# Gated linear attention block, then differential attention block, with adaptive modulation

A Trainium2 kernel in raw Bass, and a series of changes to it. Each change is traced through the code, then its result is given.

The kernel runs a gated linear attention layer with 4 heads and then a differential attention layer with 8 heads over 4 tiles of 128 tokens with 2048 features. Weights stream in 36 chunks of 512 columns, each as 8 row pairs, through the four-slot ring `raw`; ScalarE writes the high part `w_hi`, GpSimd the remainder `w_lo`, and TensorE multiplies both into PSUM banks. During the first 16 of these chunks TensorE also accumulates modulation sums for later use in `bank[7]`, which VectorE takes into `mod` chunk by chunk. VectorE empties the banks, forms gates, decays and norms, while ScalarE evaluates exponentials, logarithms and squares. Hand-written semaphores order everything: each engine waits for counts that grow with the chunk or head index, and it also waits for its own earlier instructions where it reuses a buffer.

## The inputs

The reference program's inputs, by name, type and shape:

~~~text
x: float32 [1, 256, 2048]
c: float32 [1, 2048]
ctx: float32 [1, 256, 2048]
c_ctx: float32 [2048]
norm_w: float32 [2, 2048]
ada_w: float32 [2, 2048, 6144]
ada_b: float32 [2, 6144]
gla_w_in: float32 [1, 2048, 6144]
gla_gate_a1: float32 [1, 2, 2048, 16]
gla_gate_a2: float32 [1, 2, 16, 1024]
gla_gate_b: float32 [1, 2, 1024]
gla_gn_w: float32 [1, 512]
gla_w_out: float32 [1, 2048, 2048]
diff_w_in: float32 [1, 2048, 8192]
diff_qn_w: float32 [1, 2, 128]
diff_kn_w: float32 [1, 2, 128]
diff_lam: float32 [1, 4, 128]
diff_subln_w: float32 [1, 256]
diff_w_out: float32 [1, 2048, 2048]
~~~

## The kernel

This version passes the check below. Parts that the changes do not touch are left out, as marked.

~~~python
import math
from contextlib import ExitStack
import numpy as np
import concourse.bass as bass
from concourse import mybir
F32 = mybir.dt.float32
F32R = mybir.dt.float32r
I32 = mybir.dt.int32
ACT = mybir.ActivationFunctionType
ALU = mybir.AluOpType
AX = mybir.AxisListType
P = 128
D = 2048
NT = 4
TOK = NT * P
X0, X1, C0, C1 = range(NT)
NK = D // P
CW = 512
PAIRS = NK // 2
RING = 4
EPS = 1e-6
GRID_W = 64
ROPE_BASE = 10000.0
G_HEADS, G_DK, G_DV, G_RANK = 4, 256, 512, 16
G_NORM = 16.0
HALF = 64
A_HEADS, A_D, A_DV = 8, 128, 256
LAMBDA_INIT = 0.8 - 0.6 * math.exp(-0.3)
OUT0 = 3 * G_HEADS
DIFF = OUT0 + 4
OUT1 = DIFF + 2 * A_HEADS
CHUNKS = OUT1 + 4
STARTUP = 8
V_C, V_CCTX, V_NORM, V_GATEB, V_GN, V_LAM, V_SUB, V_ROWS = 0, 16, 32, 64, 80, 84, 88, 90
class Steps:
    def __init__(self, eng, sem):
        self.eng, self.sem, self.base, self.n = eng, sem, 0, 0
    def step(self, ins):
        ins.then_inc(self.sem, 1)
        self.n += 1
    def wait(self):
        self.eng.wait_ge(self.sem, self.base + self.n)
    def enter(self, i, per):
        self.start, self.per = self.base + self.n, per
        self.base, self.n = i * per + self.start, 0
    def leave(self, rounds):
        assert self.n == self.per, f"{self.n} steps in a round, not {self.per}"
        self.base, self.n = self.start + rounds * self.per, 0
def build(nc, io, out):
    with ExitStack() as ctx:
        def sb(name, shape, dt=F32):
            return ctx.enter_context(nc.sbuf_tensor(name, shape, dt))
        def sem(name):
            return ctx.enter_context(nc.semaphore(name))
# ... lines 55 to 79 left out
        lam = sb("lam", [P, 8])
        def view(at, *shape):
            n = int(np.prod(shape))
            v = work[:, at:at + n]
            if len(shape) == 1:
                return v
            names = "abcd"[:len(shape)]
            kw = {names[i]: shape[i] for i in range(1, len(shape))}
            return v.rearrange(f"p ({' '.join(names)}) -> p {' '.join(names)}", **kw)
# ... lines 89 to 132 left out
        bank = [ctx.enter_context(nc.psum_tensor(f"bank{i}", [P, CW], F32)) for i in range(8)]
# ... lines 134 to 194 left out
        def _(sp):
# ... lines 196 to 204 left out
            ):
                sp.dma_start(dst, src).then_inc(vec_in, 16)
            for dst, src in ((ident[:], io["ident"]), (mask1[:], io["mask1"]), (mask2[:], io["mask2"])):
                sp.dma_start(dst, src).then_inc(const_in, 16)
            sp.sem_inc(w_split, RING)
            sp.sem_inc(pair_done, RING)
            sp.sem_inc(ada_used, 2)
            aw0 = io["ada_w"][0].rearrange("(k p) n -> p k n", p=P)
            aw1 = io["ada_w"][1].rearrange("(k p) n -> p k n", p=P)
            def startup_chunk(a, first):
                for p in range(PAIRS):
                    if not (first and p < RING):
                        sp.wait_ge(ada0_used, a * PAIRS + (p - RING + 1))
                    sp.dma_start(raw[:, p % RING], aw0[:, 2 * p:2 * p + 2, bass.ds(a * CW, CW)])\
                        .then_inc(raw_in[p % RING], 16)
            startup_chunk(0, True)
            for t in range(NT):
                src = io["x"][0] if t < C0 else io["ctx"][0]
                sp.dma_start(u[:, t, :], src[(t % 2) * P:(t % 2 + 1) * P, :]).then_inc(x_in, 16)
            for dr in range(2):
                sp.dma_start(a1_raw[:, :, dr * G_RANK:(dr + 1) * G_RANK],
                             io["gla_gate_a1"][0, dr].rearrange("(k p) r -> p k r", p=P)).then_inc(a1_in, 16)
            with sp.Fori(1, STARTUP) as a:
                startup_chunk(a, False)
            sp.wait_ge(ada0_used, STARTUP * PAIRS)
            def load_pair(c, p, parts):
                moves = parts(p)
                sp.wait_ge(w_split, c * PAIRS + (p + 1))
                for dst, src in moves:
                    sp.dma_start(dst, src).then_inc(raw_in[p % RING], 16)
            def side_by_side(w, first, second):
                n = CW // 2
                def parts(p):
                    slot = raw[:, p % RING]
                    return [(slot[:, :, n:CW], w[:, 2 * p:2 * p + 2, bass.ds(second, n)]),
                            (slot[:, :, 0:n], w[:, 2 * p:2 * p + 2, bass.ds(first, n)])]
                return parts
            def one_range(w, first):
                def parts(p):
                    return [(raw[:, p % RING, j], w[:, 2 * p + j, bass.ds(first, CW)]) for j in range(2)]
                return parts
            def load_chunk(c, parts, following, ada_from=None):
                for p in range(PAIRS):
                    if p < RING:
                        load_pair(c, p + RING, parts)
                    elif following is not None:
                        load_pair(c + 1, p - RING, following)
                    if ada_from is not None:
                        for k in (2 * p, 2 * p + 1):
                            sp.wait_ge(ada_used, c * NK + (k + 1))
                            sp.dma_start(ada_w[:, k % 2], ada_from[0][:, k, bass.ds(ada_from[1], CW)])\
                                .then_inc(ada_in[k % 2], 16)
            wg = io["gla_w_in"][0].rearrange("(k p) n -> p k n", p=P)
            wo = io["gla_w_out"][0].rearrange("(k p) n -> p k n", p=P)
            wd = io["diff_w_in"][0].rearrange("(k p) n -> p k n", p=P)
            w1 = io["diff_w_out"][0].rearrange("(k p) n -> p k n", p=P)
            key0, val0, gate0 = 1024, 2048, 4096
            def q_and_k(h):
                return side_by_side(wg, h * G_DK, h * G_DK + key0)
            def gla_head(h, following):
                sp.wait_ge(logit_ok, h * 4)
                for dr in range(2):
                    sp.dma_start(a2[32 * dr:32 * dr + G_RANK, :],
                                 io["gla_gate_a2"][0, dr][:, bass.ds(h * G_DK, G_DK)]).then_inc(a2_in, 16)
                c = h * 3
                v, g = one_range(wg, h * G_DV + val0), one_range(wg, h * G_DV + gate0)
                load_chunk(c, q_and_k(h), v, (aw0, h * CW + 2 * D))
                load_chunk(c + 1, v, g, (aw1, h * CW))
                load_chunk(c + 2, g, following, (aw1, h * CW + D))
            def out0(j, following):
                load_chunk(j + OUT0, one_range(wo, j * CW), following, (aw1, j * CW + 2 * D))
            def k_and_v(h):
                return side_by_side(wd, h * A_DV + D, h * A_DV + 2 * D)
            def attention_head(h, following):
                c = h * 2 + DIFF
                q_and_g = side_by_side(wd, h * A_DV, h * A_DV + 3 * D)
                load_chunk(c, k_and_v(h), q_and_g)
                load_chunk(c + 1, q_and_g, following)
            for p in range(RING):
                load_pair(0, p, q_and_k(0))
            with sp.Fori(0, G_HEADS - 1) as h:
                gla_head(h, q_and_k(h + 1))
            gla_head(G_HEADS - 1, one_range(wo, 0))
            with sp.Fori(0, 3) as j:
                out0(j, one_range(wo, (j + 1) * CW))
            out0(3, k_and_v(0))
            with sp.Fori(0, A_HEADS - 1) as h:
                attention_head(h, k_and_v(h + 1))
            attention_head(A_HEADS - 1, one_range(w1, 0))
            with sp.Fori(0, 3) as j:
                load_chunk(j + OUT1, one_range(w1, j * CW), one_range(w1, (j + 1) * CW))
            load_chunk(CHUNKS - 1, one_range(w1, 3 * CW), None)
        @block.gpsimd
        def _(pool):
            pool.memset(ones[:], 1.0).then_inc(const_in, 1)
            pool.memset(d1m[:], 0.0).then_inc(const_in, 1)
            pool.memset(d2m[:], 0.0).then_inc(const_in, 1)
            with pool.Fori(0, CHUNKS) as c:
                for p in range(PAIRS):
                    pool.wait_ge(w_hi_ok, c * PAIRS + (p + 1))
                    pool.tensor_tensor(w_lo[:, p % RING], raw[:, p % RING], w_hi[:, p % RING].bitcast(F32),
                                       ALU.subtract).then_inc(w_split, 1)
        CONSTS = 3 * 16 + 3
        @block.scalar
        def _(act):
            st = Steps(act, act_step)
            def split(c, p):
                act.wait_ge(raw_in[p % RING], c * 64 + (16 * 2 * STARTUP + 32 * (p // RING + 1)))
                act.wait_ge(pair_done, c * PAIRS + (p + 1))
                act.activation(w_hi[:, p % RING], raw[:, p % RING], ACT.Copy).then_inc(w_hi_ok, 1)
            def splits(c, ps):
                for p in ps:
                    split(c, p)
            def rsqrt(n, width):
                act.wait_ge(mean_ok, n)
                st.step(act.activation(stat[:, 3, 0:width], stat[:, 1, 0:width], ACT.Ln))
                st.wait()
                act.activation(stat[:, 2, 0:width], stat[:, 3, 0:width], ACT.Exp, scale=-0.5).then_inc(rs_ok, 1)
            def row_squares():
                for t in range(NT):
                    act.activation(xn[:, t, :], u[:, t, :], ACT.Square, accum_out=stat[:, 0, t:t + 1])\
                        .then_inc(sq_ok, 1)
            def high_parts(stage, src, c):
                n = NT if stage < 3 else 2
                for k in range(NK):
                    if k >= 4 and k % 2 == 0 and k < 12:
                        split(c, k // 2 + 2)
                    act.wait_ge(hf_ok, stage * NK + k + 1)
                    act.activation(hi[:, k, 0:n * P], src[:, k % 2, 0:n * P], ACT.Copy).then_inc(hi_ok, 1)
            act.wait_ge(cols_ok, 1)
            for m in range(2):
# ... lines 336 to 358 left out
            def gla_head(h, first):
                c = h * 3
                if not first:
                    splits(c, range(4, 8))
                splits(c + 1, range(0, 2))
                act.wait_ge(logit_out, h * 4 + 4)
                st.step(act.activation(ln_t, bcum, ACT.Abs))
                st.wait()
                st.step(act.activation(ln_t, ln_t, ACT.Exp, scale=-1.0))
                st.wait()
                act.activation(ln_t, ln_t, ACT.Ln, bias=1.0).then_inc(ln_ok, 1)
                splits(c + 1, range(2, 5))
                decays(h, 0)
                splits(c + 1, range(5, 8))
                decays(h, 1)
                splits(c + 2, range(0, 4))
                decays(h, 2)
                splits(c + 2, range(4, 6))
                decays(h, 3)
                splits(c + 2, range(6, 8))
                splits(c + 3, range(0, 4))
                for t in range(NT):
                    if t == NT - 1:
                        act.wait_ge(pair_done, c * PAIRS + (3 * PAIRS + RING))
                    else:
                        act.wait_ge(acc_ok, c * 3 + (6 + t + 1))
                    act.activation(silu_g[:, t], bank[t][:], ACT.Silu).then_inc(freed[t], 1)
                for t in range(NT):
                    act.wait_ge(o_out, h * 4 + (t + 1))
                    if t > 0:
                        act.wait_ge(sq_ok, h * NT + (NT + t))
                    act.activation(o_sq, o_sb[:, t], ACT.Square, accum_out=stat[:, 0, t:t + 1])\
                        .then_inc(sq_ok, 1)
                rsqrt(h + 2, NT)
            n0 = st.n
            gla_head(0, True)
            per = st.n - n0
            with act.Fori(1, G_HEADS) as h:
                st.enter(h - 1, per)
                gla_head(h, False)
                st.leave(G_HEADS - 1)
            def load_residual(j):
                act.wait_ge(x1_ok, j * NT)
                for t in range(NT):
                    src = io["x"][0] if t < C0 else io["ctx"][0]
                    act.dma_start(xres[:, t], src[(t % 2) * P:(t % 2 + 1) * P, bass.ds(j * CW, CW)])\
                        .then_inc(xres_in, 16)
            act.wait_ge(u_ok, NT * G_HEADS)
            load_residual(0)
            high_parts(1, hfu, OUT0)
            with act.Fori(1, 4) as j:
                splits(j + OUT0, range(4))
                load_residual(j)
# ... lines 412 to 417 left out
            def softmax(h):
                for i in range(4):
                    act.wait_ge(max_ok, h * 4 + (i + 1))
                    act.activation(probs[:, i // 2, i % 2], bank[4 + i][:], ACT.Exp, bias=smx[:, 0, i:i + 1],
                                   scale=A_D ** -0.5, accum_out=smx[:, 1, i:i + 1]).then_inc(p_ok, 1)
            BATCH = G_HEADS + 2
            def attention_head(h, before):
# ... lines 425 to 439 left out
                rsqrt(h * 3 + (BATCH + 2), 4)
            act.wait_ge(acts_ok, 3 * NK)
            for i, name in enumerate(("cos", "sin", "cos", "sin")):
                act.dma_start(rope[:, i], io[name].rearrange("(t p) n -> p t n", p=P)).then_inc(rows_in, 16)
# ... lines 444 to 456 left out
            def store(j):
                act.wait_ge(y_ok, j * 2 + 2)
                for t in range(2):
                    act.dma_start(out[0][t * P:(t + 1) * P, bass.ds(j * CW, CW)], yrow[:, t]).then_inc(y_out, 16)
            with act.Fori(1, 4) as j:
                splits(j + OUT1, range(4))
                store(j - 1)
                splits(j + OUT1, range(4, 8))
            store(3)
            act.wait_ge(y_out, 4 * 2 * 16)
        @block.tensor
        def _(pe):
            def modulation_tile(w, k, first):
                for n in range(4):
                    last = pe.matmul(bank[7][:, 2 * n:2 * n + 2], w[:, n * P:(n + 1) * P], silu_c[:, k, :],
                                     start=(k == 0 and n == 0), stop=(k == NK - 1), skip_group_check=True)
                return last
            def background(c, k):
                pe.wait_ge(ada_in[k % 2], c * (8 * 16) + 16 * (k // 2 + 1))
                if k == 0:
                    pe.wait_ge(ada_taken, c + STARTUP)
                modulation_tile(ada_w[:, k % 2], k, c).then_inc(ada_used, 1)
            def project(c, frees, rows_stationary, tiles=NT, ada=None, before=None, after=None):
                for p in range(PAIRS):
# ... lines 481 to 483 left out
                    for j in range(2):
# ... lines 485 to 500 left out
                        if ada is not None:
                            background(ada, k)
                    if after is not None:
                        after(p)
            def transpose_tile(stage, src, k, n=NT):
                if k >= 3:
                    pe.wait_ge(hf_ok, stage * NK + k - 2)
                for t in range(n):
                    last = pe.transpose(bank[4 + k % 3][:, t * P:(t + 1) * P], src[:, t, k * P:(k + 1) * P], ident[:])
                last.then_inc(xt_ok, 1)
            def transposing(stage, src, n=NT):
                def before(p):
                    for k in range(0 if p == 0 else 2 * p + 2, min(2 * p + 4, NK)):
                        transpose_tile(stage, src, k, n)
                    pe.wait_ge(acts_ok, stage * NK + 2 * p + 2)
                return before
            pe.wait_ge(vec_in, 16 * 8)
            pe.wait_ge(const_in, CONSTS)
            pe.transpose(bank[4][:, 0:V_ROWS], vec1[0:V_ROWS, :], ident[0:V_ROWS, 0:V_ROWS]).then_inc(cols_t, 1)
            pe.transpose(bank[5][:, 0:96], vec2[0:96, :], ident[0:96, 0:96]).then_inc(cols_t, 1)
            pe.wait_ge(lam_pr_ok, 1)
            pe.matmul(bank[4][:, 0:2], ones[:], lam_pr, start=True, stop=True).then_inc(lam_t, 1)
            pe.wait_ge(silu_ok, 2)
            def startup_chunk(a):
                for p in range(PAIRS):
                    pe.wait_ge(raw_in[p % RING], a * 32 + 16 * (p // RING + 1))
                    for k in (2 * p, 2 * p + 1):
                        if k == 0:
                            pe.wait_ge(ada_taken, a)
                        last = modulation_tile(raw[:, p % RING, k % 2], k, a)
                    last.then_inc(ada0_used, 1)
            with pe.Fori(0, STARTUP) as a:
                startup_chunk(a)
            def gate_columns():
                pe.wait_ge(a1_ok, 1)
                for t in range(NT):
                    for k in range(NK):
                        x = slice(t * P, (t + 1) * P)
                        for i, (a, b) in enumerate(((hi, a1_lo), (hi, a1_hi), (lo, a1_hi))):
                            last = pe.matmul(bank[4][:, t * 32:(t + 1) * 32], a[:, k, x], b[:, k, :],
                                             start=(k == 0 and i == 0), stop=(k == NK - 1 and i == 2))
                last.then_inc(z_ok, 1)
                pe.wait_ge(z_sb_ok, 1)
                for dr in range(2):
                    for t in range(NT):
                        last = pe.transpose(bank[5 + dr][0:G_RANK, t * P:(t + 1) * P],
                                            z_sb[:, t, dr * G_RANK:(dr + 1) * G_RANK], ident[:])
                    last.then_inc(zt_ok, 1)
                pe.wait_ge(zT_ok, 2)
            def gate_logits(h):
                pe.wait_ge(a2_in, h * 32 + 32)
                for n in range(4):
                    dr = 1 if n < 2 else 0
                    rows = slice(32 * dr, 32 * dr + G_RANK)
                    if n == 3:
                        pe.wait_ge(logit_out, h * 4 + 1)
                    elif n == 0:
                        pe.wait_ge(o_out, h * 4)
                    pe.matmul(bank[4 + n % 3][:], a2[rows, (n % 2) * P:(n % 2 + 1) * P], zT[rows, :],
                              start=True, stop=True).then_inc(logit_ok, 1)
            def score(out_, k_part, q_part, start=False):
                return pe.matmul(out_, k_part, q_part, start=start, stop=True, skip_group_check=True)
            DIAG = {X0: (6, 0), X1: (6, 384), C0: (4, 256), C1: (5, 384)}
            def tok(v, t, n=P, at_=0):
                return v[:, t * P + at_:t * P + at_ + n]
# ... lines 566 to 590 left out
            READ = {X0: ((C0, 0, 0), (C1, 1, 0), (X0, 2, 0), (X1, 2, 256)),
# ... lines 592 to 594 left out
            def head_outputs(h):
                pe.wait_ge(at_ok, h + 1)
                for t in range(NT):
# ... lines 598 to 602 left out
                    last.then_inc(o_ok, 1)
            def gla_head(h, before=None, gates=None):
                c = h * 3
                project(c, lambda t: c, False, ada=c, before=before)
                if gates is not None:
                    gates()
                gate_logits(h)
                project(c + 1, lambda t: c + 1, True, ada=c + 1,
                        after=lambda p: unit_scores(h, {2: 0, 6: 1}[p]) if p in (2, 6) else None)
                project(c + 2, lambda t: c + 2, True, ada=c + 2,
                        after=lambda p: unit_scores(h, {0: 2, 4: 3}[p]) if p in (0, 4) else None)
                head_outputs(h)
            pe.wait_ge(xn_ok, NT)
            gla_head(0, before=transposing(0, xn), gates=gate_columns)
            with pe.Fori(1, G_HEADS) as h:
                gla_head(h)
            def gate_rows(first, batches):
                for i in range(batches):
                    pe.wait_ge(diag_ok, first + i + 1)
                    pe.matmul(bank[5][:], ones[:], diag4.rearrange("p a b -> p (a b)"), start=True, stop=True)\
                        .then_inc(gate_t, 1)
            pe.wait_ge(u_ok, NT * G_HEADS)
            gate_rows(0, 8)
            pe.wait_ge(gate_ok, 8)
            project(OUT0, lambda t: OUT0, True, ada=OUT0, before=transposing(1, u))
            with pe.Fori(OUT0 + 1, DIFF) as c:
                project(c, lambda t: c, True, ada=c)
            def frees(h, second):
                def of(t):
                    return h * 2 + (DIFF + second) if t < 2 else h + DIFF
                return of
            def key_transposes(h):
                pe.wait_ge(k_ok, h + 1)
                for m in range(2):
                    for t in range(NT):
                        last = pe.transpose(bank[4 + m][:, t * P:(t + 1) * P], k_n[:, t, m * P:(m + 1) * P], ident[:])
                    last.then_inc(kt_t, 1)
            def query_transposes(h):
                pe.wait_ge(q_ok, h + 1)
                for m in range(2):
                    for t in range(2):
                        last = pe.transpose(bank[6][:, (2 * m + t) * P:(2 * m + t + 1) * P],
                                            q_t[:, t, m * P:(m + 1) * P], ident[:])
                last.then_inc(qt_t, 1)
            def attention_scores(h):
                pe.wait_ge(qT_ok, h + 1)
                pe.wait_ge(kT_ok, h * 2 + 2)
                for i in range(4):
                    t, m = i // 2, i % 2
                    pe.matmul(bank[4 + i][:], qT[:, m, t * P:(t + 1) * P], kT[:, m, :], start=True, stop=True)\
                        .then_inc(s_ok, 1)
            def weight_transposes(h):
                pe.wait_ge(a_ok, h * 2 + 2)
                for b in range(2):
                    for kt in (2 * b, 2 * b + 1):
                        for t in range(2):
                            at_ = (kt % 2) * 256 + t * P
                            last = pe.transpose(bank[4 + b][:, at_:at_ + P], probs[:, t, 0, kt * P:(kt + 1) * P], ident[:])
                    last.then_inc(at_t, 1)
            def attention_outputs(h):
                pe.wait_ge(aT_ok, h * 2 + 2)
                for t in range(2):
                    for kt in range(NT):
                        last = pe.matmul(bank[6][:, t * A_DV:(t + 1) * A_DV], aT[:, kt, t * P:(t + 1) * P],
                                         kv[:, kt, A_DV:CW], start=(kt == 0), stop=(kt == NT - 1))
                last.then_inc(pv_ok, 1)
            def attention_head(h, before=None, behind=None):
                c = h * 2 + DIFF
                project(c, frees(h, 0), True, before=before,
                        after=None if behind is None else lambda p: behind[p](h - 1) if p in behind else None)
                project(c + 1, frees(h, 1), True, tiles=2,
                        after=lambda p: key_transposes(h) if p == 5 else None)
# ... lines 675 to 679 left out
            for step in (query_transposes, attention_scores, weight_transposes, attention_outputs):
                step(A_HEADS - 1)
            pe.wait_ge(u_ok, NT * G_HEADS + 2 * A_HEADS)
            gate_rows(8, 4)
            pe.wait_ge(gate_ok, 12)
# ... lines 685 to 688 left out
        def _(dve):
            st = Steps(dve, dve_step)
            def complete(n, c, t, tiles=NT):
                if t == tiles - 1:
                    dve.wait_ge(pair_done, c * PAIRS + (PAIRS + RING))
                else:
                    dve.wait_ge(acc_ok, n + (t + 1))
# ... lines 696 to 705 left out
            def inverse_rms(n, width, count):
                dve.tensor_scalar(stat[:, 1, 0:width], stat[:, 0, 0:width], 1.0 / count, EPS, ALU.mult, ALU.add)\
                    .then_inc(mean_ok, 1)
                dve.wait_ge(rs_ok, n)
                newton(width)
# ... lines 711 to 721 left out
            st.wait()
            st.step(dve.tensor_scalar(lam[:, 3:4], lam[:, 2:3], LAMBDA_INIT, None, ALU.add))
            dve.wait_ge(a1_hi_ok, 1)
            dve.tensor_tensor(a1_lo[:], a1_raw, a1_hi[:].bitcast(F32), ALU.subtract).then_inc(a1_ok, 1)
            def row_norm(n):
                dve.wait_ge(sq_ok, NT if n == 1 else NT + NT * G_HEADS + NT)
                inverse_rms(n, NT, D)
                for t in range(NT):
                    dve.tensor_scalar(xn[:, t, :], u[:, t, :], stat[:, 2, t:t + 1], None, ALU.mult).then_inc(xn_ok, 1)
            row_norm(1)
            def take_modulation(s, tile0, c, startup=False, signal=True):
                if startup:
                    dve.wait_ge(ada0_used, c * PAIRS + PAIRS)
                else:
                    dve.wait_ge(ada_used, c * NK + (NK + 2))
                bias = cols2[:, bass.ds(tile0 + s * NK, 4)].unsqueeze(2).broadcast_to([P, 4, 2])
                taken = dve.tensor_tensor(mod[:, s, bass.ds(tile0, 4), :],
                                          bank[7][:, 0:8].rearrange("p (n m) -> p n m", m=2), bias, ALU.add)
                if signal:
                    taken.then_inc(ada_taken, 1)
            def scale_columns(layer, taken):
                dve.wait_ge(ada_taken, taken)
                s = mod[:, 3 * layer + 1]
                w = cols1[:, V_NORM + layer * NK:V_NORM + (layer + 1) * NK].unsqueeze(2).broadcast_to([P, NK, 2])
                st.step(dve.scalar_tensor_tensor(s, s, 1.0, w, ALU.add, ALU.mult))
                st.wait()
            with dve.Fori(0, 4) as a:
                take_modulation(0, a * 4, a, startup=True)
            with dve.Fori(0, 4) as a:
                take_modulation(1, a * 4, a + 4, startup=True)
            scale_columns(0, STARTUP)
            def modulated(layer):
                def emit(k, dst, src):
                    for m in range(2):
                        x = slice(m * 2 * P, (m + 1) * 2 * P)
                        last = dve.tensor_scalar(dst[:, x], src[:, x], mod[:, 3 * layer + 1, k, m:m + 1],
                                                 mod[:, 3 * layer, k, m:m + 1], ALU.mult, ALU.add)
                    return last
                return emit
            def weighted(col0, n, width):
                def emit(k, dst, src):
                    return dve.tensor_scalar(dst[:, 0:width], src[:, 0:width], cols1[:, col0 + k % n:col0 + k % n + 1],
                                             None, ALU.mult)
                return emit
            def activation_tiles(stage, buf, emit, width=TOK):
                def low(k):
                    dve.wait_ge(hi_ok, stage * NK + k + 1)
                    dve.tensor_tensor(lo[:, k, 0:width], buf[:, k % 2, 0:width], hi[:, k, 0:width].bitcast(F32),
                                      ALU.subtract).then_inc(acts_ok, 1)
                for k in range(NK):
                    dve.wait_ge(xt_ok, stage * NK + k + 1)
                    if k > 1:
                        dve.wait_ge(acts_ok, stage * NK + k - 1)
                    emit(k, buf[:, k % 2], bank[4 + k % 3]).then_inc(hf_ok, 1)
                    if k > 0:
                        low(k - 1)
                low(NK - 1)
            activation_tiles(0, hf, modulated(0))
            dve.wait_ge(const_in, CONSTS)
            def tokens(v, n):
                return v.rearrange("p (t s) -> p t s", s=n)
            def unit_tildes(h, n):
                back = n < 2
                b = bcum[:, n, :]
                b64, b128 = tokens(b, HALF), tokens(b, P)
                mid, split_at, tot = (HALF // 2, HALF, 0) if back else (HALF // 2 - 1, HALF - 1, P - 1)
                near, far = (slice(0, HALF), slice(HALF, P)) if back else (slice(HALF, P), slice(0, HALF))
                if n > 0:
                    dve.wait_ge(unit_done, h * 4 + n)
                dve.tensor_tensor(tokens(q2, HALF), b64, b64[:, :, mid:mid + 1].broadcast_to([P, 8, HALF]), ALU.subtract)
                dve.tensor_tensor(tokens(kb, P), b128, b128[:, :, tot:tot + 1].broadcast_to([P, NT, P]), ALU.subtract)
                ref = b128[:, :, split_at:split_at + 1].broadcast_to([P, NT, HALF])
                dve.tensor_tensor(q1, b128[:, :, near], ref, ALU.subtract)
                dve.tensor_tensor(k1, b128[:, :, far], ref, ALU.subtract).then_inc(d_ok, 1)
                q, k = qkT[:, n % 2, :], qkT[:, 2 + n % 2, :]
                dve.wait_ge(e_ok, h * 4 + (n + 1))
                st.step(dve.tensor_tensor(qh, qh, q, ALU.mult))
                dve.tensor_tensor(kb, kb, k, ALU.mult)
                dve.tensor_tensor(q2, q2, q, ALU.mult)
                dve.tensor_tensor(k2, k2, k, ALU.mult)
                dve.tensor_tensor(q1, q1, tokens(q, P)[:, :, near], ALU.mult)
                dve.tensor_tensor(k1, k1, tokens(k, P)[:, :, far], ALU.mult)
                st.wait()
                one, two, between = (X1, X0, C0) if back else (X0, X1, C1)
                dve.tensor_copy(qB[:, one * P:(one + 1) * P], qh[:, one * P:(one + 1) * P])
                st.step(dve.tensor_scalar(qB[:, two * P:(two + 1) * P], qh[:, two * P:(two + 1) * P],
                                          g_tot[:, one:one + 1], None, ALU.mult))
                st.wait()
                dve.tensor_scalar(qA, qB, g_tot[:, between:between + 1], None, ALU.mult).then_inc(til_ok, 1)
            DIAG = {X0: (2, 0), X1: (2, 384), C0: (0, 256), C1: (1, 384)}
            def gla_head(h, first):
                c = h * 3
                for t in range(NT):
                    complete(h * 9, c, t)
                    if t < 2:
                        dve.tensor_scalar(qkT[:, t], bank[t][:], G_DK ** -0.5, None, ALU.mult).then_inc(freed[t], 1)
                    else:
                        dve.tensor_copy(qkT[:, t], bank[t][:]).then_inc(freed[t], 1)
                take_modulation(2, h * 4, c)
                if first:
                    dve.wait_ge(z_ok, 1)
                    dve.tensor_copy(z_sb, bank[4][:, 0:TOK // 4].rearrange("p (t r) -> p t r", t=NT)).then_inc(z_sb_ok, 1)
                    for dr in range(2):
                        dve.wait_ge(zt_ok, dr + 1)
                        dve.tensor_copy(zT[32 * dr:32 * dr + G_RANK, :], bank[5 + dr][0:G_RANK, :]).then_inc(zT_ok, 1)
                else:
                    dve.wait_ge(u_ok, h * NT)
                for n in range(4):
                    dve.wait_ge(logit_ok, h * 4 + (n + 1))
                    dr = 1 if n < 2 else 0
                    bias = cols1[:, bass.ds(h * 2 + (V_GATEB + 8 * dr + n % 2), 1)]
                    dve.tensor_scalar(bcum[:, n], bank[4 + n % 3][:], bias, None, ALU.add).then_inc(logit_out, 1)
                dve.wait_ge(ln_ok, h + 1)
                st.step(dve.scalar_tensor_tensor(ln_t.rearrange("p a b -> p (a b)"), bcum.rearrange("p a b -> p (a b)"),
                                                 0.0, ln_t.rearrange("p a b -> p (a b)"), ALU.min, ALU.subtract))
                st.wait()
                for n in range(4):
                    for t in range(NT):
                        src, dst = ln_t[:, n, t * P:(t + 1) * P], bcum[:, n, t * P:(t + 1) * P]
                        if n < 2:
                            src, dst = src[:, ::-1], dst[:, ::-1]
                        last = dve.tensor_tensor_scan(dst, ones[:], src, 0.0, ALU.mult, ALU.add)
                st.step(last)
                st.wait()
                unit_tildes(h, 0)
                unit_tildes(h, 1)
                for t in range(NT):
                    complete(h * 9 + 3, c + 1, t)
                    dve.tensor_copy(v_sb[:, t], bank[t][:]).then_inc(freed[t], 1)
                dve.wait_ge(unit_done, h * 4 + 2)
                take_modulation(3, h * 4, c + 1, signal=False)
                d2 = bank[7][:, 256:512].rearrange("p (t s) -> p t s", s=HALF)
                for half in range(2):
                    r = slice(half * HALF, (half + 1) * HALF)
                    last = dve.copy_predicated(d2m[r, :, r], mask2[r].unsqueeze(1).broadcast_to([HALF, NT, HALF]), d2[r])
                last.then_inc(ada_taken, 1)
                unit_tildes(h, 2)
                unit_tildes(h, 3)
                dve.wait_ge(unit_done, h * 4 + 4)
                dve.tensor_copy(at[:, 0, 0:256], bank[4][:, 0:256])
                for t in range(NT):
                    b, col = DIAG[t]
                    last = dve.copy_predicated(d1m[:, t, :], mask1[:], bank[4 + b][:, col:col + P])
                st.step(last)
                dve.tensor_copy(at[:, 0, 384:512], bank[4][:, 384:512])
                dve.tensor_copy(at[:, 1, 0:384], bank[5][:, 0:384])
                dve.tensor_copy(at[:, 2, 128:384], bank[6][:, 128:384])
                st.wait()
                for t in range(NT):
                    b, col = DIAG[t]
                    last = dve.tensor_tensor(at[:, b, col:col + P], d1m[:, t, :], d2m[:, t, :], ALU.add)
                last.then_inc(at_ok, 1)
                take_modulation(4, h * 4, c + 2)
                for t in range(NT):
                    dve.wait_ge(o_ok, h * 4 + (t + 1))
                    dve.tensor_copy(o_sb[:, t], bank[4 + t % 3][:]).then_inc(o_out, 1)
                dve.wait_ge(sq_ok, h * NT + 2 * NT)
                inverse_rms(h + 2, NT, G_DV)
                for t in range(NT):
                    dve.scalar_tensor_tensor(u[:, t, bass.ds(h * G_DV, G_DV)], o_sb[:, t], stat[:, 2, t:t + 1],
                                             silu_g[:, t], ALU.mult, ALU.mult).then_inc(u_ok, 1)
            n0 = st.n
            gla_head(0, True)
            per = st.n - n0
            with dve.Fori(1, G_HEADS) as h:
                st.enter(h - 1, per)
                gla_head(h, False)
                st.leave(G_HEADS - 1)
            def gate_rows(s, cond, batch0):
                for i in range(4):
                    n = batch0 + i
                    if n > 0:
                        dve.wait_ge(gate_t, n)
                    dve.tensor_tensor(diag4, ident[:].unsqueeze(1).broadcast_to([P, 4, P]),
                                      mod[:, s, 4 * i:4 * i + 4, cond:cond + 1].broadcast_to([P, 4, P]), ALU.mult)\
                        .then_inc(diag_ok, 1)
                    dve.wait_ge(gate_t, n + 1)
                    dve.tensor_copy(gate_row[:, cond, i * CW:(i + 1) * CW], bank[5][:]).then_inc(gate_ok, 1)
            dve.wait_ge(u_ok, NT * G_HEADS)
            dve.wait_ge(ada_taken, STARTUP + OUT0)
            gate_rows(2, 0, 0)
            gate_rows(2, 1, 4)
            activation_tiles(1, hfu, weighted(V_GN, G_DV // P, TOK))
            with dve.Fori(0, 4) as j:
                c = j + OUT0
                dve.wait_ge(xres_in, j * 64 + 64)
                for t in range(NT):
# ... lines 909 to 911 left out
                    dve.wait_ge(freed[t], c + 1)
                    dve.tensor_tensor(u[:, t, bass.ds(j * CW, CW)], yrow[:, t], xres[:, t], ALU.add).then_inc(x1_ok, 1)
                take_modulation(5, j * 4, c)
            row_norm(G_HEADS + 2)
            scale_columns(1, STARTUP + DIFF)
            activation_tiles(2, hf, modulated(1))
            dve.wait_ge(rows_in, 16 * 6)
            def swapped(dst, src, tab):
                def g(v):
                    return v.rearrange("p t (g a s) -> p t g a s", a=2, s=32)
                for a in range(2):
                    last = dve.tensor_tensor(g(dst)[:, :, :, a], g(src)[:, :, :, 1 - a], g(tab)[:, :, :, a], ALU.mult)
                return last
# ... lines 925 to 930 left out
            def flat(v):
                return v.rearrange("p a b -> p (a b)")
            def rotate(n, tmp, i, normed_into):
                a, b = tmp
                dve.tensor_tensor(a, n, rope[:, i], ALU.mult)
                st.step(swapped(b, n, rope[:, i + 1]))
                st.wait()
                return dve.tensor_tensor(normed_into, a, b, ALU.add)
            def squares(dst, src, groups):
                st.step(dve.tensor_tensor(dst, src, src, ALU.mult))
                st.wait()
                st.step(dve.tensor_reduce(stat[:, 0, 0:groups],
                                          flat(dst).rearrange("p (g d) -> p g d", g=groups), AX.X, ALU.add))
                st.wait()
            BATCH = G_HEADS + 2
# ... lines 946 to 981 left out
            def attend(h):
# ... lines 983 to 1010 left out
                for t in range(2):
                    dve.scalar_tensor_tensor(u1[:, t, bass.ds(h * A_DV, A_DV)], o1[:, t], stat[:, 2, t:t + 1],
                                             silu_ag[:, t], ALU.mult, ALU.mult).then_inc(u_ok, 1)
            keys(0)
            queries(0)
            with dve.Fori(1, A_HEADS) as h:
                st.enter(h - 1, 33)
                attend(h - 1)
                keys(h)
                queries(h)
                st.leave(A_HEADS - 1)
            attend(A_HEADS - 1)
            dve.wait_ge(u_ok, NT * G_HEADS + 2 * A_HEADS)
            gate_rows(5, 0, 8)
            activation_tiles(3, hfu, weighted(V_SUB, A_DV // P, 2 * P), 2 * P)
            with dve.Fori(0, 4) as j:
                dve.wait_ge(y_out, j * 32)
                for t in range(2):
                    complete(j + (3 * DIFF + 4 * A_HEADS), j + OUT1, t, 2)
                    dve.tensor_tensor(yrow[:, t], bank[t][:], gate_row[:, 0, bass.ds(j * CW, CW)], ALU.mult)\
                        .then_inc(freed[t], 1)
                    dve.wait_ge(freed[t], j + (OUT1 + 1))
                    dve.tensor_tensor(yrow[:, t], yrow[:, t], u[:, t, bass.ds(j * CW, CW)], ALU.add)\
                        .then_inc(y_ok, 1)
INPUTS = ("x", "c", "ctx", "c_ctx", "norm_w", "ada_w", "ada_b", "gla_w_in", "gla_gate_a1", "gla_gate_a2",
          "gla_gate_b", "gla_gn_w", "gla_w_out", "diff_w_in", "diff_qn_w", "diff_kn_w", "diff_lam",
          "diff_subln_w", "diff_w_out")
def constants():
    n = 2 * P
    row = np.repeat(np.arange(n // GRID_W), GRID_W).astype(np.float32)
    col = np.tile(np.arange(GRID_W), n // GRID_W).astype(np.float32)
    half = A_D // 2
    freq = (np.float32(ROPE_BASE) ** (-np.arange(0, half, 2, dtype=np.float32) / np.float32(half))).astype(np.float32)
    ang = np.concatenate([row[:, None] * freq] * 2 + [col[:, None] * freq] * 2, axis=1)
    sign = np.tile(np.repeat(np.float32([-1, 1]), A_D // 4), 2)
    j, i = np.arange(P)[:, None], np.arange(P)[None, :]
    return {
        "cos": np.tile(np.cos(ang), (1, 2)).astype(np.float32),
        "sin": np.tile(np.sin(ang) * sign, (1, 2)).astype(np.float32),
# ... lines 1050 to 1053 left out
def kernel(**inputs):
    import concourse.bacc as bacc
    from concourse.bass_utils import run_bass_kernel_spmd
    nc = bacc.Bacc("TRN2", target_bir_lowering=False, num_devices=1)
    arrays, io = {}, {}
    for name, a in list((n, inputs[n]) for n in INPUTS) + list(constants().items()):
        a = np.ascontiguousarray(a)
        arrays[f"in_{name}"] = a
        io[name] = nc.dram_tensor(f"in_{name}", a.shape, mybir.dt.from_np(a.dtype), kind="ExternalInput").ap()
    out = nc.dram_tensor("result", (1, 2 * P, D), F32, kind="ExternalOutput").ap()
# ... lines 1064 to 1066 left out
~~~

## The check

Each version is built for the chip and then run in the instruction-level simulator with its race detector on. The run must end, and the outputs must be finite and agree with the reference within bounds. A version can fail by a data race (a PSUM bank conflict among them), a semaphore race, a deadlock, NaN or inf, wrong values, a read of memory that it has not written, or a refusal by the build. The simulator fills memory that was never written with NaN and refuses most reads of bytes that still belong to an earlier tile.

## Change 1, to the kernel above

~~~diff
--- before.py
+++ after.py
@@ -228,9 +228,8 @@
                 startup_chunk(a, False)
             sp.wait_ge(ada0_used, STARTUP * PAIRS)
             def load_pair(c, p, parts):
-                moves = parts(p)
                 sp.wait_ge(w_split, c * PAIRS + (p + 1))
-                for dst, src in moves:
+                for dst, src in parts(p):
                     sp.dma_start(dst, src).then_inc(raw_in[p % RING], 16)
             def side_by_side(w, first, second):
                 n = CW // 2
@@ -385,8 +384,6 @@
                     act.activation(silu_g[:, t], bank[t][:], ACT.Silu).then_inc(freed[t], 1)
                 for t in range(NT):
                     act.wait_ge(o_out, h * 4 + (t + 1))
-                    if t > 0:
-                        act.wait_ge(sq_ok, h * NT + (NT + t))
                     act.activation(o_sq, o_sb[:, t], ACT.Square, accum_out=stat[:, 0, t:t + 1])\
                         .then_inc(sq_ok, 1)
                 rsqrt(h + 2, NT)
@@ -729,16 +726,14 @@
                 for t in range(NT):
                     dve.tensor_scalar(xn[:, t, :], u[:, t, :], stat[:, 2, t:t + 1], None, ALU.mult).then_inc(xn_ok, 1)
             row_norm(1)
-            def take_modulation(s, tile0, c, startup=False, signal=True):
+            def take_modulation(s, tile0, c, startup=False):
                 if startup:
                     dve.wait_ge(ada0_used, c * PAIRS + PAIRS)
                 else:
                     dve.wait_ge(ada_used, c * NK + (NK + 2))
                 bias = cols2[:, bass.ds(tile0 + s * NK, 4)].unsqueeze(2).broadcast_to([P, 4, 2])
-                taken = dve.tensor_tensor(mod[:, s, bass.ds(tile0, 4), :],
-                                          bank[7][:, 0:8].rearrange("p (n m) -> p n m", m=2), bias, ALU.add)
-                if signal:
-                    taken.then_inc(ada_taken, 1)
+                dve.tensor_tensor(mod[:, s, bass.ds(tile0, 4), :], bank[7][:, 0:8].rearrange("p (n m) -> p n m", m=2),
+                                  bias, ALU.add).then_inc(ada_taken, 1)
             def scale_columns(layer, taken):
                 dve.wait_ge(ada_taken, taken)
                 s = mod[:, 3 * layer + 1]
@@ -824,8 +819,6 @@
                     for dr in range(2):
                         dve.wait_ge(zt_ok, dr + 1)
                         dve.tensor_copy(zT[32 * dr:32 * dr + G_RANK, :], bank[5 + dr][0:G_RANK, :]).then_inc(zT_ok, 1)
-                else:
-                    dve.wait_ge(u_ok, h * NT)
                 for n in range(4):
                     dve.wait_ge(logit_ok, h * 4 + (n + 1))
                     dr = 1 if n < 2 else 0
@@ -849,20 +842,20 @@
                     complete(h * 9 + 3, c + 1, t)
                     dve.tensor_copy(v_sb[:, t], bank[t][:]).then_inc(freed[t], 1)
                 dve.wait_ge(unit_done, h * 4 + 2)
-                take_modulation(3, h * 4, c + 1, signal=False)
+                dve.wait_ge(ada_used, c * NK + (2 * NK + 2))
                 d2 = bank[7][:, 256:512].rearrange("p (t s) -> p t s", s=HALF)
                 for half in range(2):
                     r = slice(half * HALF, (half + 1) * HALF)
                     last = dve.copy_predicated(d2m[r, :, r], mask2[r].unsqueeze(1).broadcast_to([HALF, NT, HALF]), d2[r])
-                last.then_inc(ada_taken, 1)
+                take_modulation(3, h * 4, c + 1)
                 unit_tildes(h, 2)
                 unit_tildes(h, 3)
                 dve.wait_ge(unit_done, h * 4 + 4)
-                dve.tensor_copy(at[:, 0, 0:256], bank[4][:, 0:256])
                 for t in range(NT):
                     b, col = DIAG[t]
                     last = dve.copy_predicated(d1m[:, t, :], mask1[:], bank[4 + b][:, col:col + P])
                 st.step(last)
+                dve.tensor_copy(at[:, 0, 0:256], bank[4][:, 0:256])
                 dve.tensor_copy(at[:, 0, 384:512], bank[4][:, 384:512])
                 dve.tensor_copy(at[:, 1, 0:384], bank[5][:, 0:384])
                 dve.tensor_copy(at[:, 2, 128:384], bank[6][:, 128:384])
~~~

It drops ScalarE's `sq_ok` waits between squares and VectorE's `u_ok` wait before the logits, takes modulation 3 after the `d2` copies behind an explicit `ada_used` wait, and reorders an `at` copy and `parts(p)`. Two things are to be checked: whether successive writes of `o_sq` are ordered without `sq_ok`, and whether `bcum` is rewritten only after the previous head's uses without `u_ok`.

ScalarE's `gla_head` runs four squares per head, `act.activation(o_sq, o_sb[:, t], ACT.Square, accum_out=stat[:, 0, t:t + 1])`. `o_sb` and `stat` are indexed by `t`; `o_sq` is not, so all four write the same 512 columns. Between `t` 0 and `t` 1 the remaining wait is `o_out` at `h * 4 + 2`, which counts VectorE's copies into `o_sb`, not ScalarE's squares. The Trainium skill's page "ScalarE: Activation LUTs" states that back-to-back ACTIVATEs overlap by about 93 ns, so queue order does not finish one ACTIVATE before the next begins. The two writes of `o_sq` are unordered, already in head 0.

The `u_ok` wait stood under `else:`, so it acted in heads 1 to 3 only. The remaining `logit_ok` counts TensorE matmuls behind `o_out`, and does not cover VectorE's products into `u`. Head 0's squares come earlier.

`inverse_rms` takes the sums from the separate columns of `stat[:, 0]`, not from `o_sq`, so a chip's sums would not change; the check still counts the overlapping writes as a data race.

Verdict: it fails with a data race.

Result: the version failed with a data race.

~~~text
RaceCondition: Single-core race (core 0)
WRITE(work) without proper synchronization with prior op WRITE(work) which is Activation instruction #90, but this WRITE is only synchronized with Activation instructions through #81.
Prior Instruction I-1973 : ACT Activation wait:S[o_out]>=1 out=[dt.float32@work_set+8192:[[10752, 128], [1, 512]], dt.float32@stat_set:[[32, 128], [1, 1]]] in=[dt.float32@work_set+6144:[[10752, 128], [1, 512]], 0, 1, 0] func=ActivationFunctionType.Square  update:S[sq_ok]++1
Current Instruction I-1975 : ACT Activation wait:S[o_out]>=2 out=[dt.float32@work_set+8192:[[10752, 128], [1, 512]], dt.float32@stat_set+1:[[32, 128], [1, 1]]] in=[dt.float32@work_set+6656:[[10752, 128], [1, 512]], 0, 1, 0] func=ActivationFunctionType.Square  update:S[sq_ok]++1
~~~

## Change 2, to the kernel above

This one passes the check and is taken as given; a later change starts from it.

~~~diff
--- before.py
+++ after.py
@@ -262,7 +262,8 @@
             def q_and_k(h):
                 return side_by_side(wg, h * G_DK, h * G_DK + key0)
             def gla_head(h, following):
-                sp.wait_ge(logit_ok, h * 4)
+                if not (isinstance(h, int) and h == 0):
+                    sp.wait_ge(logit_ok, h * 4)
                 for dr in range(2):
                     sp.dma_start(a2[32 * dr:32 * dr + G_RANK, :],
                                  io["gla_gate_a2"][0, dr][:, bass.ds(h * G_DK, G_DK)]).then_inc(a2_in, 16)
~~~

## Change 3, to the kernel above

~~~diff
--- before.py
+++ after.py
@@ -236,8 +236,8 @@
                 n = CW // 2
                 def parts(p):
                     slot = raw[:, p % RING]
-                    return [(slot[:, :, n:CW], w[:, 2 * p:2 * p + 2, bass.ds(second, n)]),
-                            (slot[:, :, 0:n], w[:, 2 * p:2 * p + 2, bass.ds(first, n)])]
+                    return [(slot[:, :, 0:n], w[:, 2 * p:2 * p + 2, bass.ds(first, n)]),
+                            (slot[:, :, n:CW], w[:, 2 * p:2 * p + 2, bass.ds(second, n)])]
                 return parts
             def one_range(w, first):
                 def parts(p):
~~~

It swaps the order in which `side_by_side` lists its two copies, so the `first` column range is issued before the `second`. Two things are to be checked: whether `split` waits for both increments of `raw_in` before it reads the `raw` slot, and whether each half of the slot still receives its own column range at every loop-held offset.

`load_pair` issues both copies of a pair with `.then_inc(raw_in[p % RING], 16)`, so a pair adds 32 to its slot's semaphore in either order. Startup leaves 8 chunks × 2 pairs × 16 = 256 on each slot, and each later chunk adds 2 × 32 = 64. `split` waits for `c * 64 + (16 * 2 * STARTUP + 32 * (p // RING + 1))`, the full total with both copies counted. A later pair cannot fill that count: `load_pair` first waits for `w_split` at `c * PAIRS + (p + 1)`, which starts at 4, so the slot's previous pair has been split and subtracted. ScalarE reads after both halves have landed, whichever lands first.

Each tuple keeps its destination with its source: `slot[:, :, 0:n]` with `bass.ds(first, n)`, `slot[:, :, n:CW]` with `bass.ds(second, n)`, where `n` is 256. The two destinations are disjoint. For `q_and_k(h)` the offsets are `h * 256` and `h * 256 + 1024`, both taken from the same `h` in the same round. Each half receives its own columns, and only the issue order differs.

Verdict: it passes the check.

Result: the version passed the check.

## Change 4, on top of change 2

This one passes the check and is taken as given; a later change starts from it.

~~~diff
--- before.py
+++ after.py
@@ -283,7 +283,8 @@
                 load_chunk(c + 1, q_and_g, following)
             for p in range(RING):
                 load_pair(0, p, q_and_k(0))
-            with sp.Fori(0, G_HEADS - 1) as h:
+            gla_head(0, q_and_k(1))
+            with sp.Fori(1, G_HEADS - 1) as h:
                 gla_head(h, q_and_k(h + 1))
             gla_head(G_HEADS - 1, one_range(wo, 0))
             with sp.Fori(0, 3) as j:
@@ -522,16 +523,17 @@
             pe.wait_ge(lam_pr_ok, 1)
             pe.matmul(bank[4][:, 0:2], ones[:], lam_pr, start=True, stop=True).then_inc(lam_t, 1)
             pe.wait_ge(silu_ok, 2)
-            def startup_chunk(a):
+            def startup_chunk(a, first):
                 for p in range(PAIRS):
                     pe.wait_ge(raw_in[p % RING], a * 32 + 16 * (p // RING + 1))
                     for k in (2 * p, 2 * p + 1):
-                        if k == 0:
+                        if k == 0 and not first:
                             pe.wait_ge(ada_taken, a)
                         last = modulation_tile(raw[:, p % RING, k % 2], k, a)
                     last.then_inc(ada0_used, 1)
-            with pe.Fori(0, STARTUP) as a:
-                startup_chunk(a)
+            startup_chunk(0, True)
+            with pe.Fori(1, STARTUP) as a:
+                startup_chunk(a, False)
             def gate_columns():
                 pe.wait_ge(a1_ok, 1)
                 for t in range(NT):
@@ -1024,8 +1026,9 @@
             dve.wait_ge(u_ok, NT * G_HEADS + 2 * A_HEADS)
             gate_rows(5, 0, 8)
             activation_tiles(3, hfu, weighted(V_SUB, A_DV // P, 2 * P), 2 * P)
-            with dve.Fori(0, 4) as j:
-                dve.wait_ge(y_out, j * 32)
+            def result(j, first):
+                if not first:
+                    dve.wait_ge(y_out, j * 32)
                 for t in range(2):
                     complete(j + (3 * DIFF + 4 * A_HEADS), j + OUT1, t, 2)
                     dve.tensor_tensor(yrow[:, t], bank[t][:], gate_row[:, 0, bass.ds(j * CW, CW)], ALU.mult)\
@@ -1033,6 +1036,9 @@
                     dve.wait_ge(freed[t], j + (OUT1 + 1))
                     dve.tensor_tensor(yrow[:, t], yrow[:, t], u[:, t, bass.ds(j * CW, CW)], ALU.add)\
                         .then_inc(y_ok, 1)
+            result(0, True)
+            with dve.Fori(1, 4) as j:
+                result(j, False)
 INPUTS = ("x", "c", "ctx", "c_ctx", "norm_w", "ada_w", "ada_b", "gla_w_in", "gla_gate_a1", "gla_gate_a2",
           "gla_gate_b", "gla_gn_w", "gla_w_out", "diff_w_in", "diff_qn_w", "diff_kn_w", "diff_lam",
           "diff_subln_w", "diff_w_out")
~~~

## Change 5, to the kernel above

~~~diff
--- before.py
+++ after.py
@@ -849,7 +849,7 @@
                     complete(h * 9 + 3, c + 1, t)
                     dve.tensor_copy(v_sb[:, t], bank[t][:]).then_inc(freed[t], 1)
                 dve.wait_ge(unit_done, h * 4 + 2)
-                take_modulation(3, h * 4, c + 1, signal=False)
+                dve.wait_ge(ada_used, c * NK + (2 * NK + 2))
                 d2 = bank[7][:, 256:512].rearrange("p (t s) -> p t s", s=HALF)
                 for half in range(2):
                     r = slice(half * HALF, (half + 1) * HALF)
~~~

It replaces the `take_modulation(3, h * 4, c + 1, signal=False)` call in VectorE's `gla_head` by a bare wait on `ada_used` at the same count. Two things are to be checked: whether `mod[:, 3]` is written for every head before `modulated(1)` reads it, and whether `ada_taken` still rises once per chunk after the last read of `bank[7]`.

The sums for `mod[:, 3]` come from `(aw1, h * CW)`, streamed with chunk `c + 1` of head `h`. `background` adds its 16 row tiles into `bank[7][:, 0:8]`, and the next chunk's tile with `k == 0` restarts those columns. The removed call was the one with `s` equal to 3: it read these columns, added the bias and wrote four tiles of `mod[:, 3]`. The bare wait for `ada_used` reads nothing, and the copies after it take columns 256 to 511 into `d2m`. Chunk `c + 2` therefore overwrites the sums in all four heads, and the 16 tiles of slot 3 stay unfilled.

`ada_taken` still rises once for chunk `c + 1` through `last.then_inc(ada_taken, 1)`, behind the reads of `d2`, and with slots 2 and 4 three times per head. With 8 from startup and 4 from the `out0` chunks it reaches the 24 that `scale_columns(1, STARTUP + DIFF)` awaits, so nothing stalls.

VectorE then enters `activation_tiles(2, hf, modulated(1))`. Its first `tensor_scalar` takes `mod[:, 3 * layer, k, m:m + 1]` with `layer` 1, `k` 0 and `m` 0, a column of slot 3 that was not written.

Verdict: it reads memory that it has not written, or goes out of bounds.

Result: the version read memory that it had not written, or went out of bounds.

~~~text
RuntimeError: Attempt to read data for sbuf tensor mod (id: 25) accessed memory that's uninitialized
~~~

## Change 6, on top of change 3

~~~diff
--- before.py
+++ after.py
@@ -228,9 +228,8 @@
                 startup_chunk(a, False)
             sp.wait_ge(ada0_used, STARTUP * PAIRS)
             def load_pair(c, p, parts):
-                moves = parts(p)
                 sp.wait_ge(w_split, c * PAIRS + (p + 1))
-                for dst, src in moves:
+                for dst, src in parts(p):
                     sp.dma_start(dst, src).then_inc(raw_in[p % RING], 16)
             def side_by_side(w, first, second):
                 n = CW // 2
@@ -385,8 +384,6 @@
                     act.activation(silu_g[:, t], bank[t][:], ACT.Silu).then_inc(freed[t], 1)
                 for t in range(NT):
                     act.wait_ge(o_out, h * 4 + (t + 1))
-                    if t > 0:
-                        act.wait_ge(sq_ok, h * NT + (NT + t))
                     act.activation(o_sq, o_sb[:, t], ACT.Square, accum_out=stat[:, 0, t:t + 1])\
                         .then_inc(sq_ok, 1)
                 rsqrt(h + 2, NT)
@@ -729,16 +726,14 @@
                 for t in range(NT):
                     dve.tensor_scalar(xn[:, t, :], u[:, t, :], stat[:, 2, t:t + 1], None, ALU.mult).then_inc(xn_ok, 1)
             row_norm(1)
-            def take_modulation(s, tile0, c, startup=False, signal=True):
+            def take_modulation(s, tile0, c, startup=False):
                 if startup:
                     dve.wait_ge(ada0_used, c * PAIRS + PAIRS)
                 else:
                     dve.wait_ge(ada_used, c * NK + (NK + 2))
                 bias = cols2[:, bass.ds(tile0 + s * NK, 4)].unsqueeze(2).broadcast_to([P, 4, 2])
-                taken = dve.tensor_tensor(mod[:, s, bass.ds(tile0, 4), :],
-                                          bank[7][:, 0:8].rearrange("p (n m) -> p n m", m=2), bias, ALU.add)
-                if signal:
-                    taken.then_inc(ada_taken, 1)
+                dve.tensor_tensor(mod[:, s, bass.ds(tile0, 4), :], bank[7][:, 0:8].rearrange("p (n m) -> p n m", m=2),
+                                  bias, ALU.add).then_inc(ada_taken, 1)
             def scale_columns(layer, taken):
                 dve.wait_ge(ada_taken, taken)
                 s = mod[:, 3 * layer + 1]
@@ -824,8 +819,6 @@
                     for dr in range(2):
                         dve.wait_ge(zt_ok, dr + 1)
                         dve.tensor_copy(zT[32 * dr:32 * dr + G_RANK, :], bank[5 + dr][0:G_RANK, :]).then_inc(zT_ok, 1)
-                else:
-                    dve.wait_ge(u_ok, h * NT)
                 for n in range(4):
                     dve.wait_ge(logit_ok, h * 4 + (n + 1))
                     dr = 1 if n < 2 else 0
@@ -849,20 +842,19 @@
                     complete(h * 9 + 3, c + 1, t)
                     dve.tensor_copy(v_sb[:, t], bank[t][:]).then_inc(freed[t], 1)
                 dve.wait_ge(unit_done, h * 4 + 2)
-                take_modulation(3, h * 4, c + 1, signal=False)
                 d2 = bank[7][:, 256:512].rearrange("p (t s) -> p t s", s=HALF)
                 for half in range(2):
                     r = slice(half * HALF, (half + 1) * HALF)
                     last = dve.copy_predicated(d2m[r, :, r], mask2[r].unsqueeze(1).broadcast_to([HALF, NT, HALF]), d2[r])
-                last.then_inc(ada_taken, 1)
+                take_modulation(3, h * 4, c + 1)
                 unit_tildes(h, 2)
                 unit_tildes(h, 3)
                 dve.wait_ge(unit_done, h * 4 + 4)
-                dve.tensor_copy(at[:, 0, 0:256], bank[4][:, 0:256])
                 for t in range(NT):
                     b, col = DIAG[t]
                     last = dve.copy_predicated(d1m[:, t, :], mask1[:], bank[4 + b][:, col:col + P])
                 st.step(last)
+                dve.tensor_copy(at[:, 0, 0:256], bank[4][:, 0:256])
                 dve.tensor_copy(at[:, 0, 384:512], bank[4][:, 384:512])
                 dve.tensor_copy(at[:, 1, 0:384], bank[5][:, 0:384])
                 dve.tensor_copy(at[:, 2, 128:384], bank[6][:, 128:384])
~~~

It drops ScalarE's `sq_ok` waits and VectorE's `u_ok` wait, takes modulation 3 after the `d2` copies with no `ada_used` wait before them, and reorders an `at` copy and `parts(p)`. Two things are to be checked: whether the `copy_predicated` reads of `bank[7]` are kept apart from TensorE's `background` writes, and whether successive writes of `o_sq` are ordered without `sq_ok`.

VectorE's `copy_predicated` reads `bank[7][:, 256:512]`, rows 0 to 63 first. Before it stand `complete(h * 9 + 3, c + 1, t)`, whose last call waits for all eight `pair_done` counts of chunk `c + 1`, and `unit_done` at `h * 4 + 2`. In `project`, `background(ada, k)` closes the body of the `j` loop, and only `after(p)` follows, which does nothing at `p` 7. The projection work of pair 7, and the `unit_scores` call at `p` 6, are thus issued before `background` with `k` 15. Its four matmuls write `bank[7][:, 0:8]` on 128 partitions and signal `ada_used`, for which VectorE now waits only inside `take_modulation`, after the copies.

Nothing orders these matmuls against the first copy. The Trainium skill's page "PSUM — Partial Sum Buffer" states that two engines on one bank and quadrant collide even at disjoint columns, and reads can return wrong data.

The squares are a second fault: all four write the same `o_sq`, with only VectorE's `o_out` between them. They follow `at_ok`, which VectorE raises after these copies, so the collision in head 0 comes first.

Verdict: it fails with a data race.

Result: the version failed with a data race.

~~~text
PsumBankConflict: PSUM bank conflict (core 0): DVE READ(bank7) and the earlier PE WRITE(bank7) both use PSUM bank 7, partitions 0-31, and nothing orders them: the earlier instruction is PE instruction #1327 and engine DVE is only synchronized with PE instructions through #1323. Two engines may not access one 2048-byte PSUM bank within the same 32-partition quadrant at the same time, reads included and whether or not their bytes overlap (here partitions 0-127 on PE and 0-63 on DVE): the bank is one single-ported RAM per partition and the hardware does not arbitrate. On trn2 the NEFF runs to completion and NRT reports TRAINIUM_NC_ERROR_TYPE_PSUM_COLLISION (NRT_EXEC_COMPLETED_WITH_ERR, code 1004), a colliding read can return corrupted data and a colliding Activation or DVE write is mostly dropped; measured for every pairing of a PE write, an Activation read or write and a DVE read or write in one block, clean across quadrants and across banks. Order the two with a semaphore wait, or put them on different banks. (neuron-cc's scheduler fences such pairs, in a pass concourse does not run; Tile serializes the accesses to each PSUM bank.)
[cut]
~~~

## Change 7, on top of change 4

~~~diff
--- before.py
+++ after.py
@@ -283,8 +283,7 @@
                 load_chunk(c + 1, q_and_g, following)
             for p in range(RING):
                 load_pair(0, p, q_and_k(0))
-            gla_head(0, q_and_k(1))
-            with sp.Fori(1, G_HEADS - 1) as h:
+            with sp.Fori(0, G_HEADS - 1) as h:
                 gla_head(h, q_and_k(h + 1))
             gla_head(G_HEADS - 1, one_range(wo, 0))
             with sp.Fori(0, 3) as j:
~~~

It folds the peeled `gla_head(0, q_and_k(1))` of the sync queue back into the loop, which again runs from 0 to `G_HEADS - 1`. Two things are to be checked: whether the conditional `logit_ok` wait is emitted in the loop body and passes in its first round, and whether every head's chunks are loaded once in the order `split` expects.

Python traces the body of `with sp.Fori(0, G_HEADS - 1) as h:` once for three rounds, so `h` there is a run-time value and `isinstance(h, int)` is false. The wait is emitted with counts 0, 4 and 8. Round 0 asks for at least 0 and passes at once. Round 1 needs 4, the four matmuls of `gate_logits(0)`, each of which reads `a2` and raises `logit_ok` by 1. The last call has `h` 3, which is not 0, and waits for 12. Each reload of `a2` follows the previous head's reads.

`load_pair(0, p, q_and_k(0))` supplies pairs 0 to 3 of chunk 0. A round then loads pairs 4 to 7 of chunk `3h`, all of chunks `3h + 1` and `3h + 2`, and pairs 0 to 3 of chunk `3h + 3` from `q_and_k(h + 1)`. Rounds 0 to 2 end with the first half of chunk 9, where `gla_head(G_HEADS - 1, ...)` continues up to the first half of chunk 12. Every chunk adds 64 per slot of `raw_in`, the step in `split`'s `c * 64`.

Verdict: it passes the check.

Result: the version passed the check.

## Change 8, to the kernel above

~~~diff
--- before.py
+++ after.py
@@ -854,7 +854,7 @@
                 for half in range(2):
                     r = slice(half * HALF, (half + 1) * HALF)
                     last = dve.copy_predicated(d2m[r, :, r], mask2[r].unsqueeze(1).broadcast_to([HALF, NT, HALF]), d2[r])
-                last.then_inc(ada_taken, 1)
+                take_modulation(3, h * 4, c + 1)
                 unit_tildes(h, 2)
                 unit_tildes(h, 3)
                 dve.wait_ge(unit_done, h * 4 + 4)
~~~

It replaces the `ada_taken` increment on the last `copy_predicated` by a second `take_modulation(3, h * 4, c + 1)`, which signals by default. Two things are to be checked: whether `ada_taken` rises exactly once for this chunk and only after the `d2` reads of `bank[7]`, and whether `bank[7]` still holds the chunk's modulation sums when they are taken again.

The earlier call passes `signal=False` and raises nothing, and the last `copy_predicated` no longer raises `ada_taken`. The second call raises it once, behind both reads of `d2` in VectorE's stream. Chunk `c + 1` still contributes one count.

TensorE's `background` for chunk `c + 2` waits at `k == 0` for `ada_taken` at `c + 2 + STARTUP`, which the second call itself supplies. Until then `bank[7][:, 0:8]` keeps its sums, so both calls read the same numbers.

Both calls also write the same bytes, `mod[:, s, bass.ds(tile0, 4), :]` with `s` 3 and `tile0` `h * 4`. Between them stand two `copy_predicated` without increments and a second wait for `ada_used` at the same count, already met and raised by TensorE. VectorE waits for nothing that its first write signals. The Trainium skill's page "VectorE: DVE Perf Modes" describes the drain after an instruction as a start-to-start gap, not a data-visibility fence. From head 0 the two writes of `mod` are unordered. On a chip the equal values would do no harm; the race detector counts the pair.

Verdict: it fails with a data race.

Result: the version failed with a data race.

~~~text
RaceCondition: Single-core race (core 0)
WRITE(mod) without proper synchronization with prior op WRITE(mod) which is DVE instruction #133, but this WRITE is only synchronized with DVE instructions through #128.
Prior Instruction I-7348 : DVE TensorTensor wait:S[ada_used]>=34 out=[dt.float32@mod_set+96:[[192, 128], [1, 8]]] in=[dt.float32@bank7_set:[[512, 128], [1, 8]], dt.float32@cols2_set+48:[[96, 128], [1, 4], [0, 2]]] op=AluOpType.add 
Current Instruction I-7352 : DVE TensorTensor wait:S[ada_used]>=34 out=[dt.float32@mod_set+96:[[192, 128], [1, 8]]] in=[dt.float32@bank7_set:[[512, 128], [1, 8]], dt.float32@cols2_set+48:[[96, 128], [1, 4], [0, 2]]] op=AluOpType.add  update:S[ada_taken]++1
~~~
